# A change to a kernel

A Trainium2 kernel in Tile. Each change is traced through the code before it is run; then its result is given, and at the end why.

## The inputs

From the reference program:

~~~python
D_MODEL = 2048
BATCH = 1
SEQ = 1024
DEPTH = 1
DEC_BATCH = 1
DEC_SEQ = 512
PAST_LEN = 128
N_MEM = 256
DIL_PAIRS = ((128, 1), (512, 4), (2048, 16))
N_DIL = 3
A_HEADS = 4
A_HD = 128
A_WIDTH = A_HEADS * A_HD
B_HEADS = 8
Q_LORA = 512
KV_LORA = 512
D_NOPE = 128
D_ROPE = 64
D_V = 128
B_WIDTH = B_HEADS * D_V
ROPE_BASE = 10000.0
Q_BLOCK = 128
C_HEADS = 4
C_HD = 128
C_WIDTH = C_HEADS * C_HD
D_MIX = A_WIDTH + B_WIDTH + C_WIDTH
N_BUCKETS = 32
MAX_DISTANCE = 1024
EPS = 1e-6
NEG = -1e30
IN_SIZES = (N_DIL * A_WIDTH, A_WIDTH, A_WIDTH, A_WIDTH,
            Q_LORA, KV_LORA, D_ROPE, B_WIDTH,
            C_WIDTH, C_WIDTH)
D_IN = sum(IN_SIZES)
kernel_name = 'hybrid_dilated_mla_memory_encoder'
_drawn_inputs = setup_inputs
def setup_inputs(seed: int = 0) -> dict:
    key = jax.random.key(seed)
    ks = jax.random.split(key, 16)
    def w(k, shape, fan_in):
        return jax.random.normal(k, shape, jnp.float32) * (fan_in ** -0.5)
    def gain(k, dim):
        return 1.0 + 0.01 * jax.random.normal(k, (DEPTH, dim), jnp.float32)
    return {
        'x_prompt': jax.random.normal(ks[0], (BATCH, SEQ, D_MODEL), jnp.float32),
        'x_sample': jax.random.normal(ks[1], (DEC_BATCH, DEC_SEQ, D_MODEL), jnp.float32),
        'mem_prompt': jax.random.normal(ks[2], (BATCH, N_MEM, D_MODEL), jnp.float32),
        'mem_sample': jax.random.normal(ks[3], (DEC_BATCH, N_MEM, D_MODEL), jnp.float32),
        'pre_gain': gain(ks[4], D_MODEL),
        'w_in': w(ks[5], (DEPTH, D_MODEL, D_IN), D_MODEL),
        'q_gain': gain(ks[6], Q_LORA),
        'w_uq': w(ks[7], (DEPTH, Q_LORA, B_HEADS * (D_NOPE + D_ROPE)), Q_LORA),
        'kv_gain': gain(ks[8], KV_LORA),
        'w_ukv': w(ks[9], (DEPTH, KV_LORA, B_HEADS * (D_NOPE + D_V)), KV_LORA),
        'mem_gain': gain(ks[10], D_MODEL),
        'w_mem_kv': w(ks[11], (DEPTH, D_MODEL, 2 * C_WIDTH), D_MODEL),
        'w_out': w(ks[12], (DEPTH, D_MIX, D_MODEL), D_MIX),
        'post_gain': gain(ks[13], D_MODEL),
        'rel_bias': 0.5 * jax.random.normal(ks[14], (N_BUCKETS, N_DIL * A_HEADS), jnp.float32),
    }
def setup_inputs(seed=0):
    import zlib
    import numpy as np
    out = dict(_drawn_inputs(seed))
    spreads = {}
    factors = {'pre_gain': 4.446, 'q_gain': 8.0, 'kv_gain': 8.0, 'mem_gain': 8.0, 'post_gain': 7.833}
    for name, (base, spread) in spreads.items():
        noise = np.random.default_rng([zlib.crc32(name.encode()), seed]).standard_normal(out[name].shape)
        drawn = base * np.exp(spread * noise) if base else spread * noise
        out[name] = __import__('jax').numpy.asarray(drawn.astype(out[name].dtype))
    for name, factor in factors.items():
        out[name] = (out[name] * factor).astype(out[name].dtype)
    return out
~~~

## The kernel

This version passes the check below. Parts that the changes do not touch are left out, as marked.

~~~python
from contextlib import ExitStack
import numpy as np
import concourse.bass as bass
import concourse.tile as tile
from concourse import mybir
from concourse.masks import make_identity
from concourse._compat import with_exitstack
F32 = mybir.dt.float32
F32R = mybir.dt.float32r
AF = mybir.ActivationFunctionType
ALU = mybir.AluOpType
AX = mybir.AxisListType
# ... lines 13 to 16 left out
P = 128
D = 2048
NC_D = D // P
T_P, T_S = 1024, 512
NT = T_P + T_S
N_MEM = 256
EPS = 1e-6
A_SCALE = 128 ** -0.5
# ... lines 25 to 29 left out
REQS = ((0, T_P), (T_P, T_S))
C_AQ, C_AK, C_AV, C_AG = 0, 1536, 2048, 2560
C_CQ, C_CKV, C_KR, C_BG = 3072, 3584, 4096, 4160
C_XQ, C_XG = 5184, 5696
# ... lines 34 to 52 left out
        self.at = {}
    def put(self, step, fn, *args):
        self.at.setdefault(step, []).append((fn, args))
    def run(self, step):
        for fn, args in self.at.pop(step, []):
            fn(*args)
@with_exitstack
def hybrid_layer(ctx: ExitStack, tc: tile.TileContext, x_prompt, x_sample, mem_prompt, mem_sample,
# ... lines 61 to 63 left out
    w_in, w_uq, w_ukv, w_mem_kv, w_out = (w[0] for w in (w_in, w_uq, w_ukv, w_mem_kv, w_out))
    x_rows = lambda t: (x_prompt[0, t:t + P, :] if t < T_P else x_sample[0, t - T_P:t - T_P + P, :])
    y_rows = lambda t: (y_prompt[0, t:t + P, :] if t < T_P else y_sample[0, t - T_P:t - T_P + P, :])
    consts = ctx.enter_context(tc.tile_pool(name="consts", bufs=1))
    dram = ctx.enter_context(tc.tile_pool(name="scratch", bufs=1, space=DRAM))
    def pool(**kw):
        return tc.tile_pool(reuse_waits="tile", **kw)
    def scratch(name, shape):
        return dram.tile(list(shape), F32, name=name)
    qaT = [scratch(f"qaT{i}", (P, NT)) for i in range(12)]
    kaT = [scratch(f"kaT{i}", (P, NT)) for i in range(4)]
    agT = [scratch(f"agT{i}", (P, NT)) for i in range(4)]
    cT = {k: scratch(f"c{k}T", (512, NT)) for k in ("q", "kv")}
    krT = scratch("krT", (64, NT))
    ksT = scratch("ksT", (P, NT))
    bgT = [scratch(f"bgT{i}", (P, NT)) for i in range(8)]
    xqT = [scratch(f"xqT{i}", (2 * P, NT)) for i in range(4)]
    xgT = [scratch(f"xgT{i}", (P, NT)) for i in range(4)]
    va = scratch("va", (NT, 512))
# ... lines 83 to 94 left out
    ident = consts.tile([P, P], F32, name="ident")
# ... lines 96 to 99 left out
    nc.scalar.activation(warm, eps, AF.Copy, scale=2.0)
# ... lines 101 to 104 left out
    def f(ap):
        return ap.bitcast(F32)
    def f32r(ap):
        return ap.bitcast(F32R)
    low = ExitStack()
# ... lines 110 to 113 left out
    with ExitStack() as ph:
# ... lines 115 to 120 left out
        ep = ph.enter_context(pool(name="small", bufs=1))
        LEAD = 4
        steps, before, after = [], Timeline(), Timeline()
        def ring(name, *shape):
            return rp.tile([P] + list(shape), F32, tag="ring", name=name)
        def product_bank():
            return ps_m.tile([P, 512], F32, tag="m", name="m")
        def turn_bank():
            return ps_t.tile([P, 512], F32, tag="t", name="t")
        def stage():
            return sp.tile([P, 512], F32, tag="st", name="st")
        def store_parts(out, st, i):
            H = ep.tile([P, 512], F32R, tag="junk" + "vs"[i % 2], name="H")
# ... lines 134 to 137 left out
        def split_weights(shape, src, scale=1.0, engine=nc.vector):
            H = op.tile([P] + shape, F32R, tag="H", name="wH")
            L = op.tile([P] + shape, F32R, tag="L", name="wL")
            if scale == 1.0:
                nc.scalar.copy(H, src)
                engine.tensor_sub(L, src, f(H))
            else:
                nc.scalar.activation(H, src, AF.Copy, scale=scale)
                nc.vector.scalar_tensor_tensor(L, src, scale, f(H), op0=ALU.mult, op1=ALU.subtract)
            return H, L
# ... lines 148 to 159 left out
        def as_rows(rc, n, rr):
            pt = turn_bank()
            for i in range(n):
                nc.tensor.transpose(pt[:, P * i:P * i + P], rc[:, i:i + 1].to_broadcast([P, P]), ident)
            nc.vector.tensor_copy(rr[:, :P * n], pt[:, :P * n])
            return rr[:, :P * n]
        OPS = ("A11", "A12", "S3", "S2", "A22", "S1", "S4")
# ... lines 167 to 177 left out
        def mem_weights(col, k, c0=0, c1=4):
# ... lines 179 to 188 left out
        def mem_turn(c):
# ... lines 190 to 192 left out
            H, L = (t[:, c % 4, :] for t in mem["h", k])
            pt = turn_bank()
# ... lines 195 to 203 left out
        def mem_rows():
            mem["rr"] = as_rows(mem["rc"], 4, ep.tile([P, 512], F32, tag="sq", name="mrr"))
        def mem_step(col, c):
            def prep():
                engine = nc.gpsimd if MP[0] <= c + col // 32 < MP[1] else nc.vector
                mem["op"].append(split_weights([512], mem["w", col, c // 4][:, c % 4, :], engine=engine))
            def run():
                if c == 0:
                    mem["acc"] = [product_bank() for _ in range(4)]
                wH, wL = mem["op"].pop(0)
                hH, hL = (t[:, c % 4, :] for t in mem["h", c // 4])
                for j, a in enumerate(mem["acc"]):
                    s = slice(P * j, P * j + P)
                    for i, (w, h) in enumerate(((wH, hH), (wH, hL), (wL, hH))):
                        lhsT, rhs = (w[:, s], h) if col == 0 else (h[:, s], w)
                        nc.tensor.matmul(a, lhsT=lhsT, rhs=rhs, start=(c == 0 and i == 0),
                                         stop=(c == NC_D - 1 and i == 2))
# ... lines 221 to 225 left out
                    nc.vector.tensor_mul(st, a, mem["rr"])
                    out = mkT[j][:P], mkT[j][P:]
                else:
                    nc.vector.tensor_scalar(st, a, mem["rc"][:, j:j + 1], None, op0=ALU.mult)
                    out = mv[0, P * j:P * j + P], mv[1, P * j:P * j + P]
                before.put((20, 34)[col > 0] + j, store_parts, out, st, j)
        def load_other_gains():
            gains["pre"] = gain_columns("pre_c", pre_gain, NC_D)
            gains["q"] = gain_columns("q_c", q_gain, 4)
            gains["kv"] = gain_columns("kv_c", kv_gain, 4)
            gains["ones"] = ep.tile([P, 2], F32, name="ones")
# ... lines 237 to 244 left out
            before.put((3, 7, 10, 13)[k], mem_squares, k)
        before.put(2, load_other_gains)
        for c in range(NC_D):
            (after if c > 1 else before).put(c - (2 if c > 1 else LEAD), mem_turn, c)
        before.put(MI, mem_inverse)
        before.put(MI + 2, mem_rows)
        before.put(16, mem_leave, 0)
        before.put(32, mem_leave, 512)
        for col in (0, 512):
            for c in range(NC_D):
# ... lines 255 to 261 stand in the diff
            src = x_prompt[0, t0:t0 + 256] if t0 < T_P else x_sample[0, t0 - T_P:t0 - T_P + 256]
            nc.sync.dma_start(X[b, t, k], src[:, 1024 * k:1024 * k + 1024].rearrange("(i p) d -> p i d", p=P))
        def x_squares(b, t, k, i):
            if (b, t) not in ss:
                ss[b, t] = ep.tile([P, 2, 4], F32, tag="ss", name="ss", bufs=2)
            row_squares(X[b, t, k], [(i, 0, "s"), (i, 1, "v")], lambda i, j: ss[b, t][:, i, 2 * k + j:2 * k + j + 1])
        def x_inverse(b, t):
# ... lines 269 to 275 stand in the diff
                R[b, n] = place(n)
            pt = turn_bank()
            for j in range(2):
                for i in range(2):
                    nc.tensor.transpose(pt[:, P * (2 * j + i):P * (2 * j + i) + P],
                                        X[b, t, k][:, i, P * (c + j):P * (c + j) + P], ident)
            for j in range(2):
                nc.vector.scalar_tensor_tensor(R[b, n][:, c + j, :], pt[:, 256 * j:256 * j + 256],
                                               gains["pre"][:, 8 * k + c + j:8 * k + c + j + 1], rows[b, t],
# ... lines 285 to 293 stand in the diff
        def place_ring(n):
            return ring("h", 8, 256)
        SUMS = {"S3": ("A11", "A21", -1), "S1": ("A21", "A22", 1), "S2": ("A22", "S3", -1), "S4": ("A12", "S2", -1)}
        def half(b, n, i):
            return R[b, n][:, 4 * i:4 * i + 4, :]
        def combine(b, n, place, i, engine):
            x, y, sign = SUMS[n]
            out = half(b, place, i)
            (engine.tensor_add if sign > 0 else engine.tensor_sub)(out, half(b, x, i), half(b, y, i))
            if i:
                R[b, n] = R[b, place]
            elif n == "S3" or n == "S2":
                R[b, n] = R[b, place]
        def split_operand(b, n, i):
            if i == 0:
                A[b, n] = tuple(ap[n].tile([P, 8, 256], F32R, tag=n + x, name=n + x) for x in "HL")
# ... lines 310 to 342 stand in the diff
                T3[i] = ep.tile([P, 4, P], F32, tag="T3", name="T3", bufs=2)
                nc.gpsimd.tensor_sub(T3[i], block(1, 1, i), block(0, 1, i))
            def t1(i):
                nc.gpsimd.tensor_sub(block(0, 0, i), block(0, 1, i), block(0, 0, i))
            def t2(i):
# ... lines 348 to 360 stand in the diff
                    M[j] = product_bank()[:, :256]
                wH, wL = parts.pop((j, i))
                hH, hL = A[b, OPS[j]]
                for c in range(4):
                    for x, (w, h) in enumerate(((wH, hH), (wH, hL), (wL, hH))):
                        nc.tensor.matmul(M[j], lhsT=w[:, c, :], rhs=h[:, 4 * i + c, :], start=(i == c == x == 0),
                                         stop=(i == 1 and c == 3 and x == 2))
            t_1, t_2 = slice(0, 256), slice(256, 512)
            def leave(j):
                add, sub = nc.vector.tensor_add, nc.vector.tensor_sub
                if j == 0:
                    O[1] = dest(1)
                    nc.scalar.copy(O[1][:, t_1], M[0])
                elif j == 1:
                    O[0] = dest(0)
                    add(O[0][:, t_1], O[1][:, t_1], M[1])
                elif j == 3:
                    add(O[1][:, t_1], O[1][:, t_1], M[3])
                    add(O[0][:, t_2], O[1][:, t_1], M[2])
                elif j == 5:
                    add(O[1][:, t_1], O[1][:, t_1], M[5])
                    add(O[1][:, t_2], O[0][:, t_2], M[5])
                    sub(O[0][:, t_2], O[0][:, t_2], M[4])
                    finish(0, O[0])
# ... lines 385 to 405 stand in the diff
                before.put(t0 + 2 * j + 2, leave, j)
        def store(out, b, kind="copy"):
            def finish(n, st):
                c = slice(512 * b, 512 * b + 512)
                if kind == "parts":
                    return store_parts((out[n][:P, c], out[n][P:, c]), st, n)
                if kind == "silu":
                    nc.scalar.activation(st, st, AF.Silu)
                nc.sync.dma_start(out[n][:, c], st)
            return finish
        def store_tokens(b, col):
            got = {}
            def turn(i):
                pt = turn_bank().rearrange("p (q n) -> p q n", n=256)
                for q in range(2):
                    for n in range(2):
                        nc.tensor.transpose(pt[:, q, P * n:P * n + P], got[n][:, P * (2 * i + q):P * (2 * i + q) + P], ident)
                st = stage().rearrange("p (q n) -> p q n", n=256)
                nc.scalar.copy(st, pt)
                t0 = 512 * b + 256 * i
                nc.sync.dma_start(va[t0:t0 + 256, col:col + 256].rearrange("(q p) n -> p q n", p=P), st)
            def finish(n, st):
                got[n] = st
                if n:
                    for i in range(2):
                        before.put(now[0] + 2 + i, turn, i)
            return finish
        now = [0]
        def key_rope(b):
            t0 = len(steps)
            K, parts = {}, {}
            def load():
                K["w"] = ring("rw", NC_D, 64)
                nc.sync.dma_start(K["w"], w_in[:, C_KR:C_KR + 64].rearrange("(c p) n -> p c n", p=P))
            def change():
                nc.vector.tensor_sub(K["w"][:, 8:, :], K["w"][:, 8:, :], K["w"][:, :8, :])
            def prep(j, i):
                W = op.tile([P, 4, P], F32R, tag="H", name="rW")
                c = (0, 8, 8)[j] + 4 * i
                src = K["w"][:, c:c + 4, :]
                nc.scalar.copy(W[:, :, :64], src)
                nc.vector.tensor_sub(W[:, :, 64:], src, f(W[:, :, :64]))
                parts[j, i] = W
            def run(j, i):
                if j == i == 0:
                    K["acc"] = product_bank()
                W = parts.pop((j, i))
                for t, n in (((0, "A11"), (1, "S1")), ((0, "A12"),), ((1, "A22"),))[j]:
                    a = K["acc"][:, 256 * t:256 * t + 256]
                    hH, hL = A[b, n]
                    for c in range(4):
                        first, last = j == t == i == c == 0, (j, i, c) == (1 + t, 1, 3)
                        nc.tensor.matmul(a, lhsT=W[:, c, :], rhs=hH[:, 4 * i + c, :], start=first, stop=last,
                                         skip_group_check=True)
                        nc.tensor.matmul(a[:64], lhsT=W[:, c, :64], rhs=hL[:, 4 * i + c, :], start=False, stop=last,
                                         skip_group_check=True)
            def leave():
                low, st = stage()[:64], stage()[:64]
                nc.scalar.copy(low, K["acc"][64:])
                nc.vector.tensor_add(st, K["acc"][:64], low)
                nc.sync.dma_start(krT[:, 512 * b:512 * b + 512], st)
# ... lines 467 to 472 left out
        CR, SQ = {}, {}
        def low_rank(b, kind, u):
            def dest(n):
                if u == 0 and n == 1:
                    CR[kind] = ring("craw", 4, 512)
                return CR[kind][:, 2 * u + n, :]
            def finish(n, st):
                low_rank_square(kind, st, u == n == 0)
                if u == n == 1:
                    before.put(now[0] + 4, low_rank_sums, kind)
                    before.put(now[0] + 8, low_rank_norm, b, kind)
            return dest, finish
        def low_rank_square(kind, s, first):
            if first:
                SQ[kind] = ep.tile([P, 512], F32, tag="sq", name="sq")
                nc.scalar.activation(SQ[kind], s, AF.Square)
            else:
                s2 = ep.tile([P, 512], F32, tag="junks", name="s2")
                nc.scalar.activation(s2, s, AF.Square)
                nc.vector.tensor_add(SQ[kind], SQ[kind], s2)
        def low_rank_sums(kind):
            pc = turn_bank()
            for t in range(4):
                nc.tensor.matmul(pc[:, 2 * t:2 * t + 2], lhsT=SQ[kind][:, P * t:P * t + P], rhs=gains["ones"], start=True,
                                 stop=True)
            SQ[kind] = ep.tile([P, 4, 2], F32, tag="col", name="col", bufs=2)
            nc.scalar.activation(SQ[kind], pc[:, :8].rearrange("p (a b) -> p a b", b=2), AF.Sqrt, bias=eps, scale=1.0 / 512)
            nc.vector.reciprocal(SQ[kind], SQ[kind])
        def low_rank_norm(b, kind):
            pr = turn_bank()
            for i in range(4):
                nc.tensor.transpose(pr[:, P * i:P * i + P], SQ[kind][:, i, 0:1].to_broadcast([P, P]), ident)
            raw = CR[kind]
            for i in range(4):
# ... lines 507 to 512 stand in the diff
            BT["fl"] = ep.tile([P, P], F32, name="fl")
            BT["rb"], BT["oh"], BT["ub"] = t[:N_B, 0:12], t[:N_B, 16:406], t[:4, 512:512 + U_LEN]
            nc.sync.dma_start(BT["rb"], rel_bias)
            nc.sync.dma_start(BT["oh"], onehot)
            nc.sync.dma_start(BT["fl"], flip)
        def bias_rows(g):
            ub = BT["ub"]
            pu = turn_bank()
            nc.tensor.matmul(pu[:4, :130], lhsT=BT["rb"][:, 4 * g:4 * g + 4], rhs=BT["oh"][:, 130 * g:130 * g + 130],
                             start=True, stop=True)
# ... lines 523 to 525 left out
        def hankel(g, off, parts, w):
            u = u_rows[g]
            return bass.AP(tensor=u.tensor, offset=u.offset + off, ap=[[1, parts], [U_LEN, 4], [1, w]])
        kinds = ((0, P, 256), (1, P, 256), (2, 64, P), (2, 32, P))
        def bias_load(k):
            g, blk, w = kinds[k]
            t = ring("hk", 2, 4, 256)
# ... lines 533 to 541 left out
        def bias_turn(k, h):
# ... lines 543 to 548 left out
        def out_load(cb, c):
# ... lines 550 to 553 left out
            if c % 4 == 0:
                WOT[cb, "t3"] = ring("wo3", 4, 512)
        def out_sums(cb, c, i):
            lo, hi = slice(0, 512), slice(512, 1024)
            t, t3 = WOT[cb, c], WOT[cb, "t3"][:, c % 4, :]
            sub = nc.gpsimd.tensor_sub
            if i == 0:
                sub(t3, t[:, 1, hi], t[:, 0, hi])
            elif i == 1:
                sub(t[:, 0, lo], t[:, 0, hi], t[:, 0, lo])
            elif i == 2:
                sub(t[:, 0, hi], t[:, 1, hi], t[:, 0, lo])
            else:
                sub(t[:, 1, lo], t[:, 1, lo], t[:, 0, hi])
        def out_store(cb, c):
            t = WOT.pop((cb, c))
            for n, src in ((0, t[:, 0, :512]), (1, t[:, 0, 512:]), (3, t[:, 1, :512])):
                nc.sync.dma_start(WO[cb][n][:, 512 * c:512 * c + 512], src)
            if c % 4 == 3:
# ... lines 573 to 580 stand in the diff
                for k in range(2):
                    before.put(load, x_load, b, t, k)
                    for i in range(2):
                        before.put(squares + pace * (2 * k + i) // 4, x_squares, b, t, k, i)
                before.put(inverse, x_inverse, b, t)
                before.put(turn - (2 if kept else 1), x_spread, b, t)
                for k in range(2):
                    for c in range(0, 8, 2):
                        before.put(turn + pace * (8 * k + c) // 8, x_turn, b, t, k, c, place)
                    if kept:
                        before.put(turn + pace * (k + 1), h_store, b, QUARTERS[t][k], QUARTERS[t][k])
        def operands(b, t0, splits):
            for n in splits:
                for i in range(2):
                    before.put(t0 + splits[n] + i, split_operand, b, n, i)
        def sums(b, t0, at, places, pace):
            for n in at:
                for i in range(2):
                    before.put(t0 + at[n] + pace * i, combine, b, n, places[n], i, nc.vector)
        quarters(0, ((8, 10, 12, 15, 2), (10, 13, 15, 18, 2)), place_first, False)
# ... lines 601 to 659 stand in the diff
                now[0] = t
                before.run(t)
                while ready < min(n_steps, t + (2 if t < 20 else LEAD) + 1):
                    steps[ready][0]()
                    ready += 1
                if t >= 0:
                    steps[t][1]()
                after.run(t)
        now[0] = n_steps
        last_leave = lambda rest=before, at=n_steps: rest.run(at)
    with ExitStack() as ph:
# ... lines 671 to 675 left out
        def bank():
            return ps.tile([P, 512], F32, tag="acc", name="acc")
# ... lines 678 to 683 left out
                raw = lp.tile([P, 2, 512], F32, tag="craw", name="craw", bufs=2)
# ... lines 685 to 687 left out
        def split_c(kind, s, engine):
            H, L = halves(cp.tile([P, 2, 4, 512], F32R, tag="c", name="c"))
# ... lines 690 to 694 left out
        W, RAW = {}, {}
# ... lines 696 to 703 left out
        def split_w(key):
            H = lp.tile([P, 4, P], F32R, tag="sH", name="sH", bufs=2)
# ... lines 706 to 709 left out
        def up_block(kind, key, s, out, scale):
            wH, wL = W[key]
            H, L = CN[kind, s]
# ... lines 713 to 724 left out
            def leave():
                if key[0] == "qr":
                    return leave_rotated()
                st = sp.tile([P, 512], F32, tag="st", name="lst", bufs=2)
                if scale is None:
                    nc.vector.tensor_copy(st, a)
                else:
                    nc.vector.tensor_scalar(st, a, scale, None, op0=ALU.mult)
                nc.sync.dma_start(out[:, 512 * s:512 * s + 512], st)
            return leave
        rotated, TB, KR = [], [], {}
        def load_tables():
            for p0 in (0, 512):
                TB.append(tp.tile([P, 2, 512], F32, tag="vL", name="qrt", bufs=2))
# ... lines 739 to 741 left out
            st = sp.tile([P, 512], F32, tag="st", name="qrst", bufs=2)
            nc.vector.tensor_add(st, x[:, 0, :], x[:, 1, :])
            nc.sync.dma_start(out[:, 512 * s:512 * s + 512], st)
        def key_rope_fetch(s):
            x = vp.tile([P, 2, 512], F32, tag="vH", name="krx", bufs=3)
            src = krT[:, 512 * s:512 * s + 512]
# ... lines 748 to 752 left out
        def key_rope(s):
            x = KR.pop(s)
            nc.vector.tensor_mul(x, x, TB[s % 2])
            nc.vector.tensor_add(x[:, 0, :], x[:, 0, :], x[:, 1, :])
            H = f32r(x[:, 1, :])
            nc.scalar.copy(H, x[:, 0, :])
            nc.vector.tensor_sub(x[64:, 0, :], x[64:, 0, :], f(H[64:]))
            nc.scalar.copy(H[64:], x[64:, 0, :])
            nc.sync.dma_start(ksT[:, 512 * s:512 * s + 512], f(H))
# ... lines 762 to 769 left out
        def v_split(g):
            H = vp.tile([P, 4, 256], F32R, tag="vH", name="vH", bufs=3)
# ... lines 772 to 776 left out
        def v_block(g, t):
            wH, wL = W["v", g]
            H, L = CN["kv", t // 4]
# ... lines 780 to 786 left out
            def leave():
                st = sp.tile([P, 2, 256], F32, tag="st", name="lstv", bufs=2)
                nc.vector.tensor_copy(st, a.rearrange("p (a b) -> p a b", a=2))
                nc.sync.dma_start(vb[g][P * t:P * t + 2 * P, :].rearrange("(a p) e -> p a e", p=P), st)
# ... lines 791 to 834 left out
        def dil_plan(r, g):
            T = REQS[r][1]
# ... lines 837 to 855 left out
        QK, PR, ST = {}, {}, {}
# ... lines 857 to 914 left out
        def merge_rows(r, pair):
            T = REQS[r][1]
# ... lines 917 to 919 left out
            rows = qp.tile([P, T_P], F32, tag="rows", name="rows")[:, :T]
# ... lines 921 to 928 left out
        def merge_weights(r, pair):
            T = REQS[r][1]
# ... lines 931 to 991 left out
        OUT, ACC, XP, GT = {}, {}, {}, {}
# ... lines 993 to 1055 left out
        before, after = Timeline(), Timeline()
# ... lines 1057 to 1116 left out
    with ExitStack() as ph:
        kp = ph.enter_context(pool(name="kp", bufs=6))
        parts = {n: ph.enter_context(pool(name=f"parts_{n}", bufs=2 + (n == "v"))) for n in "kvqr"}
        xc = ph.enter_context(pool(name="xc", bufs=2))
        bp = ph.enter_context(pool(name="bp", bufs=2))
        def bank(tag, bufs=1):
# ... lines 1123 to 1141 left out
        def split(r, h, n, engine=nc.gpsimd):
            T = REQS[r][1]
            x = RW.pop((r, h, n))
            H = parts[n].tile([P, T_P], F32R, tag="H", name=n + "H")[:, :T]
            L = parts[n].tile([P, T_P], F32R, tag="L", name=n + "L")[:, :T]
# ... lines 1147 to 1180 left out
        def turn(u, kc):
            pp = bank("pp", 2)
            for qt in range(4):
                nc.tensor.transpose(pp[:, P * qt:P * qt + P], PT[u + (qt,)][:, P * kc:P * kc + P], ident)
            H = bp.tile([P, 512], F32R, tag="pH", name="pH", bufs=4)
            nc.scalar.copy(H, pp)
            return pp, H
# ... lines 1188 to 1191 left out
        O = {}
# ... lines 1193 to 1204 left out
                def leave():
                    c = slice(t0 + 512 * qb, t0 + 512 * qb + 512)
                    y = sp.tile([P, 512], F32, tag="y", name="y")
                    nc.vector.tensor_mul(y, o, GT.pop(u))
                    nc.sync.dma_start(yT[4 + h][:, c], y)
# ... lines 1210 to 1271 left out
        groups = [(r, h, qb) for r in range(2) for h in range(4) for qb in range(REQS[r][1] // 512)]
# ... lines 1273 to 1285 left out
        prep = Timeline()
        AT = ((-4, 1, 3, 5, 7), (-4, 0, 1, 2, 4))
# ... lines 1288 to 1294 left out
        first = 4 * next(i for i, u in enumerate(units) if u[0] == 1)
# ... lines 1296 to 1363 left out
        before, after = Timeline(), Timeline()
        A, RAW, WR, WS, BK, AT_, Z = {}, {}, {}, {}, {}, {}, {}
        S2 = gp.tile([P, 2 * NQ, 4], F32, name="zss")
# ... lines 1367 to 1375 left out
        def y_sum(out, x, y, c, sign=-1, at=None):
# ... lines 1377 to 1379 left out
        def y_split(n, slot, c, engine=nc.vector):
# ... lines 1381 to 1387 left out
            RAW["S2", c] = yp.tile([P, HT], F32, tag="y", name="y")
# ... lines 1389 to 1413 left out
        OPS = ("A11", "A12", "S3", "S1", "S2", "A22", "S4")
# ... lines 1415 to 1418 left out
                BK[q] = ps.tile([P, 512], F32, tag="acc", name="acc")
# ... lines 1420 to 1434 left out
                    Z["row", q] = slots[1].tile([P, 1536], F32, tag=f"s1{q}", name="row")
# ... lines 1436 to 1481 left out
                n, tiles = 1, [slots[1].tile([P, 1536], F32, tag=f"s1{6 + i}", name="row") for i in range(2)]
# ... lines 1483 to 1504 left out
            t = slots[2].tile([P, 3, 512], F32, tag=f"s2{6 + i}", name="rest")
# ... lines 1506 to 1508 left out
        def finish(q, own, split=False):
# ... lines 1510 to 1526 left out
        at = {x: i for i, x in enumerate(order)}
# ... lines 1528 to 1531 left out
        for i, (load, split) in enumerate(((9, 6), (8, 5), (7, 4), (6, 3), (5, 3), (4, 2), (3, 1), (3, 0))):
# ... lines 1533 to 1633 left out
~~~

## The check

Each version is built for the chip and then run in the instruction-level simulator with its race detector on. The run must end, and the outputs must be finite and agree with the reference within bounds. A version can fail by a data race, a semaphore race, a deadlock, NaN or inf, wrong values, a read of memory that it has not written, or a refusal by the build. The simulator fills memory that was never written with NaN and refuses most reads of bytes that still belong to an earlier tile. Tile gives a tile its slot at its first write; tiles of one tag take their slots in the order in which the code first writes them, while other ready work may be reordered; a deadlock over slots is found when the kernel is built.

## Change 1, to the kernel above

~~~diff
--- before.py
+++ after.py
@@ -255,7 +255,7 @@
                 steps.append(mem_step(col, c))
         X, R, A, ss, rc, rows = {}, {}, {}, {}, {}, {}
         QUARTERS = (("A11", "A12"), ("A21", "A22"))
-        hT = {(b, n): scratch(f"h{n}{b}", (P, D)) for b in (1, 2) for n in OPS + ("A21",)}
+        hT = {(b, n): scratch(f"h{n}{b}", (P, D)) for b in (1, 2) for n in ("A11", "A12", "A21", "A22")}
         def x_load(b, t, k):
             X[b, t, k] = ring("x", 2, 1024)
             t0 = 512 * b + 256 * t
@@ -269,7 +269,7 @@
             rc[b, t] = ep.tile([P, 2], F32, tag="rc", name="rc", bufs=2)
             inverse_rms(rc[b, t], ss[b, t])
         def x_spread(b, t):
-            rows[b, t] = as_rows(rc[b, t], 2, stage() if b else ep.tile([P, 512], F32, tag="T3", name="rr", bufs=2))
+            rows[b, t] = as_rows(rc[b, t], 2, stage() if b == 1 else ep.tile([P, 512], F32, tag="T3", name="rr", bufs=2))
         def x_turn(b, t, k, c, place):
             n = QUARTERS[t][k]
             if c == 0:
@@ -285,9 +285,6 @@
                                                op0=ALU.mult, op1=ALU.mult)
         def h_store(b, n, tile):
             nc.sync.dma_start(hT[b, n], R[b, tile].rearrange("p c t -> p (c t)"))
-        def h_load(b, n):
-            R[b, n] = ring("h", 8, 256)
-            nc.sync.dma_start(R[b, n].rearrange("p c t -> p (c t)"), hT[b, n])
         def place_first(n):
             tag = {"A11": "A22H", "A12": "A22L"}.get(n)
             return ap["A22"].tile([P, 8, 256], F32, tag=tag, name="h") if tag else place_ring(n)
@@ -310,33 +307,15 @@
             H, L = (t[:, 4 * i:4 * i + 4, :] for t in A[b, n])
             src = half(b, n, i)
             nc.scalar.copy(H, src)
-            (nc.gpsimd if b and (n, i) in LP else nc.vector).tensor_sub(L, src, f(H))
+            nc.vector.tensor_sub(L, src, f(H))
         SUMS_W = {}
         def pair(b, col, dest, finish, scale=1.0):
             t0 = len(steps)
-            if b == 0:
-                SUMS_W[col] = [scratch(f"w{n}{col}", (P, 8 * w)) for n, w in ((0, 256), (1, 256), (3, P))]
+            SUMS_W[col] = scratch(f"w{col}", (P, 16 * P))
             B, T3, M, O, parts = {}, {}, {}, {}, {}
             def load(k):
                 B[k] = ring("w", 8, 256)
                 nc.sync.dma_start(B[k], w_in[1024 * k:1024 * k + 1024, col:col + 256].rearrange("(c p) n -> p c n", p=P))
-            def store_sums(k):
-                if k < 2:
-                    nc.sync.dma_start(SUMS_W[col][k], B[k].rearrange("p c n -> p (c n)"))
-                else:
-                    for i in range(2):
-                        nc.sync.dma_start(SUMS_W[col][2][:, 512 * i:512 * i + 512], T3[i].rearrange("p c n -> p (c n)"))
-            def load_first():
-                B["first"] = ring("w", 16, P)
-                nc.sync.dma_start(B["first"], w_in[:, col:col + P].rearrange("(c p) n -> p c n", p=P))
-            def load_sums(k):
-                if k < 2:
-                    B[k] = ring("w", 8, 256)
-                    nc.sync.dma_start(B[k].rearrange("p c n -> p (c n)"), SUMS_W[col][k])
-                else:
-                    for i in range(2):
-                        T3[i] = ep.tile([P, 4, P], F32, tag="T3", name="T3", bufs=2)
-                        nc.sync.dma_start(T3[i].rearrange("p c n -> p (c n)"), SUMS_W[col][2][:, 512 * i:512 * i + 512])
             def block(k, n, i):
                 return B[k][:, 4 * i:4 * i + 4, P * n:P * n + P]
             def t3(i):
@@ -348,13 +327,14 @@
                 nc.gpsimd.tensor_sub(block(0, 1, i), block(1, 1, i), block(0, 0, i))
             def t4(i):
                 nc.gpsimd.tensor_sub(block(1, 0, i), block(0, 1, i), block(1, 0, i))
+            def store_t3():
+                for i in range(2):
+                    nc.sync.dma_start(SUMS_W[col][:, 512 * i:512 * i + 512], T3[i].rearrange("p c n -> p (c n)"))
+            def store_t4():
+                nc.sync.dma_start(SUMS_W[col][:, 1024:].rearrange("p (c n) -> p c n", n=P), B[1][:, :, :P])
             def prep(j, i):
-                if b and j < 2:
-                    src = B["first"][:, 8 * j + 4 * i:8 * j + 4 * i + 4, :]
-                elif j == 2:
-                    src = T3[i]
-                else:
-                    src = block(*((0, 0), (1, 0), None, (0, 1), (1, 0), (0, 0), (1, 1))[j], i)
+                src = (block(0, 0, i), block(1, 0, i), T3.get(i), block(0, 1, i), block(1, 0, i), block(0, 0, i),
+                       block(1, 1, i))[j]
                 parts[j, i] = split_weights([4, P], src, scale)
             def run(j, i):
                 if i == 0:
@@ -385,21 +365,15 @@
                 elif j == 6:
                     add(O[1][:, t_1], O[1][:, t_1], M[6])
                     finish(1, O[1])
-            if b == 0:
-                before.put(t0 - 10, load, 0)
-                before.put(t0 - 9, load, 1)
-                for i in range(2):
-                    before.put(t0 - 4 + i, t3, i)
-                    after.put(t0 - 4 + i, t1, i)
-                    after.put(t0 - 3 + i, t2, i)
-                    after.put(t0 - 1 + i, t4, i)
-                for k, at in ((2, 1), (0, 3), (1, 5)):
-                    after.put(t0 + at, store_sums, k)
-            else:
-                before.put(t0 - 12, load_first)
-                before.put(t0 - 9, load_sums, 2)
-                before.put(t0 - 7, load_sums, 0)
-                before.put(t0 - 5, load_sums, 1)
+            before.put(t0 - 10, load, 0)
+            before.put(t0 - 9, load, 1)
+            for i in range(2):
+                before.put(t0 - 4 + i, t3, i)
+                after.put(t0 - 4 + i, t1, i)
+                after.put(t0 - 3 + i, t2, i)
+                after.put(t0 - 1 + i, t4, i)
+            after.put(t0 + 1, store_t3)
+            after.put(t0 + 4, store_t4)
             for j in range(7):
                 for i in range(2):
                     steps.append((lambda j=j, i=i: prep(j, i), lambda j=j, i=i: run(j, i)))
@@ -507,6 +481,194 @@
                 nc.vector.scalar_tensor_tensor(raw[:, i, :], raw[:, i, :], gains[kind][:, i:i + 1], pr, op0=ALU.mult,
                                                op1=ALU.mult)
             nc.sync.dma_start(cT[kind][:, 512 * b:512 * b + 512].rearrange("(c p) t -> p c t", p=P), raw)
+        SLOT = (("A11", "A12"), ("S3", "S2"), ("A22", "S1"))
+        hY = {n: scratch(f"hy{n}", (P, 8 * 512)) for n in ("S1", "S3", "S4")}
+        krp = scratch("krp", (64, 512))
+        PARTS, Y = {}, {}
+        def big_load(n, i):
+            Y[n, i] = t = ring("h", 4, 512)
+            if n in hY:
+                nc.sync.dma_start(t.rearrange("p c t -> p (c t)"), hY[n][:, 2048 * i:2048 * i + 2048])
+                return
+            for u in range(2):
+                src = hT[int(n[1]), QUARTERS[u][int(n[2]) - 1]][:, 1024 * i:1024 * i + 1024]
+                nc.sync.dma_start(t[:, :, 256 * u:256 * u + 256], src.rearrange("p (c t) -> p c t", t=256))
+        def big_sum(n, x, y, place, i, sign=-1):
+            o = Y[place, i]
+            (nc.gpsimd.tensor_add if sign > 0 else nc.gpsimd.tensor_sub)(o, Y[x, i], Y[y, i])
+            Y[n, i] = o
+        def big_store(n, i):
+            nc.sync.dma_start(hY[n][:, 2048 * i:2048 * i + 2048], Y[n, i].rearrange("p c t -> p (c t)"))
+        def big_split(n, slot, i):
+            tag = SLOT[slot][i]
+            A["y", n, i] = H, L = tuple(ap[tag].tile([P, 4, 512], F32R, tag=tag + x, name=n + x) for x in "HL")
+            for c in (slice(0, 2), slice(2, 4)):
+                nc.scalar.copy(H[:, c, :], Y[n, i][:, c, :])
+                nc.vector.tensor_sub(L[:, c, :], Y[n, i][:, c, :], f(H[:, c, :]))
+        def big_part(name):
+            return ep.tile([P, 512], F32, tag="T3", name=name, bufs=2)
+        def big_pair(group, col, dest, finish, scale):
+            t0 = len(steps)
+            js = ((0, 1), (3, 5, 6), (2, 4))[group]
+            B, M, O, parts = {}, {}, {}, {}
+            if group == 0:
+                PARTS[col] = {n: scratch(f"m{n}{col}", (P, 512)) for n in "aUW"}
+            def load():
+                if group == 1:
+                    B["t"], B["b"] = ring("w", 8, 256), ring("w", 8, P)
+                    nc.sync.dma_start(B["t"], w_in[:1024, col:col + 256].rearrange("(c p) n -> p c n", p=P))
+                    nc.sync.dma_start(B["b"], w_in[1024:, col + P:col + 256].rearrange("(c p) n -> p c n", p=P))
+                    return
+                B["w"] = ring("w", 16, P)
+                nc.sync.dma_start(B["w"], SUMS_W[col].rearrange("p (c n) -> p c n", n=P) if group else
+                                  w_in[:, col:col + P].rearrange("(c p) n -> p c n", p=P))
+            def sum_1():
+                nc.gpsimd.tensor_sub(B["t"][:, :, :P], B["t"][:, :, P:], B["t"][:, :, :P])
+            def sum_2():
+                nc.gpsimd.tensor_sub(B["t"][:, :, P:], B["b"], B["t"][:, :, :P])
+            def prep(j, i):
+                c = slice(4 * i, 4 * i + 4)
+                if group == 1:
+                    src = B["t"][:, c, P:] if j == 3 else B["t"][:, c, :P] if j == 5 else B["b"][:, c, :]
+                else:
+                    k = 8 * js.index(j) + 4 * i
+                    src = B["w"][:, k:k + 4, :]
+                parts[j, i] = split_weights([4, P], src, scale)
+            def run(j, i):
+                if i == 0:
+                    M[j] = product_bank()
+                wH, wL = parts.pop((j, i))
+                hH, hL = A["y", OPS[j], i]
+                for c in range(4):
+                    for x, (w, h) in enumerate(((wH, hH), (wH, hL), (wL, hH))):
+                        nc.tensor.matmul(M[j], lhsT=w[:, c, :], rhs=h[:, c, :], start=(i == c == x == 0),
+                                         stop=(i == 1 and c == 3 and x == 2))
+            def part_load(n):
+                O[n] = stage() if n == "U" else big_part(n)
+                nc.sync.dma_start(O[n], PARTS[col][n])
+            def part_store(n):
+                nc.sync.dma_start(PARTS[col][n], O[n])
+            def out(b, n, other):
+                return dest(b, n) if dest and dest(b, n) is not None else other() if callable(other) else other
+            def leave(j):
+                add = nc.vector.tensor_add
+                if j == 0:
+                    O["a"] = stage()
+                    nc.scalar.copy(O["a"], M[0])
+                    part_store("a")
+                elif j == 1:
+                    st = out(1, 0, stage)
+                    add(st, O["a"], M[1])
+                    finish(1, 0, st)
+                elif j == 3:
+                    O["U"] = stage()
+                    add(O["U"], O["a"], M[3])
+                    part_store("U")
+                elif j == 5:
+                    O["W"] = stage()
+                    add(O["W"], O["U"], M[5])
+                    part_store("W")
+                elif j == 6:
+                    st = out(1, 1, O["a"])
+                    add(st, O["W"], M[6])
+                    finish(1, 1, st)
+                elif j == 2:
+                    st = out(2, 1, O["W"])
+                    add(st, O["W"], M[2])
+                    add(O["U"], O["U"], M[2])
+                    finish(2, 1, st)
+                else:
+                    st = out(2, 0, O["U"])
+                    nc.vector.tensor_sub(st, O["U"], M[4])
+                    finish(2, 0, st)
+            before.put(t0 - (8, 9, 8)[group], load)
+            if group == 1:
+                before.put(t0 - 6, sum_1)
+                before.put(t0 - 5, sum_2)
+                before.put(t0 - 2, part_load, "a")
+            elif group == 2:
+                before.put(t0 - 2, part_load, "W")
+                before.put(t0 - 1, part_load, "U")
+            for k, j in enumerate(js):
+                for i in range(2):
+                    steps.append((lambda j=j, i=i: prep(j, i), lambda j=j, i=i: run(j, i)))
+                before.put(t0 + 2 * k + 2, leave, j)
+        def big_tokens(col):
+            def turn(b, n, st):
+                pt = turn_bank()
+                for q in range(4):
+                    nc.tensor.transpose(pt[:, P * q:P * q + P], st[:, P * q:P * q + P], ident)
+                rows = stage()
+                nc.scalar.copy(rows, pt)
+                c = col + P * n
+                nc.sync.dma_start(va[512 * b:512 * b + 512, c:c + P].rearrange("(q p) n -> p q n", p=P),
+                                  rows.rearrange("p (q n) -> p q n", n=P))
+            def finish(b, n, st):
+                before.put(now[0] + 1, turn, b, n, st)
+            return None, finish
+        def big_low_rank(kind, u):
+            row = lambda n: slice(P * (2 * u + n), P * (2 * u + n) + P)
+            def dest(b, n):
+                if (b, n) == (1, 0):
+                    return None
+                if u == 0 and n == 1 and ("y", kind, b) not in CR:
+                    CR["y", kind, b] = CR[kind] = ap["S4"].tile([P, 4, 512], F32, tag="S4" + ("H" if kind == "q" else "L"),
+                                                               name="craw")
+                    if b == 1:
+                        for k in (0, 2):
+                            nc.sync.dma_start(CR[kind][:, k, :], cT[kind][P * k:P * k + P, 512:1024])
+                return CR[kind][:, 2 * u + n, :]
+            def finish(b, n, st):
+                if (b, n) == (1, 0):
+                    nc.sync.dma_start(cT[kind][row(0), 512:1024], st)
+                elif u == 1 and n == (b == 1):
+                    for i in range(4):
+                        before.put(now[0] + 1 + i // 2, low_rank_square, kind, CR[kind][:, i, :], i == 0)
+                    before.put(now[0] + 5, low_rank_sums, kind)
+                    before.put(now[0] + 8, low_rank_norm, b, kind)
+            return dest, finish
+        def big_key_rope(group):
+            t0 = len(steps)
+            K, parts = {}, {}
+            js = ((0, "A11"), (1, "A12")), ((0, "S1"),), ((2, "A22"),)
+            def load():
+                K["w"] = ring("rw", NC_D, 64)
+                nc.sync.dma_start(K["w"], w_in[:, C_KR:C_KR + 64].rearrange("(c p) n -> p c n", p=P))
+            def change():
+                nc.vector.tensor_sub(K["w"][:, 8:, :], K["w"][:, 8:, :], K["w"][:, :8, :])
+            def prep(j, i):
+                W = op.tile([P, 4, P], F32R, tag="H", name="rW")
+                c = (0, 8, 8)[j] + 4 * i
+                src = K["w"][:, c:c + 4, :]
+                nc.scalar.copy(W[:, :, :64], src)
+                nc.vector.tensor_sub(W[:, :, 64:], src, f(W[:, :, :64]))
+                parts[j, i] = W
+            def run(j, n, i):
+                first, last = (j, n, i) == js[group][0] + (0,), (j, n, i) == js[group][-1] + (1,)
+                if first:
+                    K["acc"] = product_bank()
+                W = parts.pop((j, i))
+                hH, hL = A["y", n, i]
+                for c in range(4):
+                    nc.tensor.matmul(K["acc"], lhsT=W[:, c, :], rhs=hH[:, c, :], start=first and c == 0,
+                                     stop=last and c == 3, skip_group_check=True)
+                    nc.tensor.matmul(K["acc"][:64], lhsT=W[:, c, :64], rhs=hL[:, c, :], start=False,
+                                     stop=last and c == 3, skip_group_check=True)
+            def leave():
+                low, st = stage()[:64], stage()[:64]
+                nc.scalar.copy(low, K["acc"][64:])
+                nc.vector.tensor_add(st, K["acc"][:64], low)
+                if group == 2:
+                    nc.sync.dma_start(low, krp)
+                    nc.vector.tensor_add(st, st, low)
+                nc.sync.dma_start(krp if group == 1 else krT[:, 512 * (1 + group // 2):512 * (2 + group // 2)], st)
+            before.put(t0 - 10, load)
+            if group == 2:
+                before.put(t0 - 6, change)
+            for j, n in js[group]:
+                for i in range(2):
+                    steps.append((lambda j=j, i=i: prep(j, i), lambda j=j, n=n, i=i: run(j, n, i)))
+            before.put(len(steps) + 1, leave)
         BT = {}
         def bias_fetch():
             t = ring("brow", D)
@@ -573,8 +735,6 @@
                 nc.sync.dma_start(WO[cb][2][:, 512 * c - 1536:512 * c + 512], WOT[cb, "t3"].rearrange("p c n -> p (c n)"))
         WOT = {}
         AT={"A11": 2, "A12": 4, "S3": 6, "S2": 8, "A22": 13, "S1": 15, "S4": 17}
-        LP=(("A12",1),("S3",1),("S2",1),("A22",1),("S1",1))
-        AL={"A11": -5, "A12": -3, "S3": 0, "S2": 2, "A22": 8, "S1": 9, "S4": 11}
         def quarters(b, at, place, kept):
             for t in range(2):
                 load, squares, inverse, turn, pace = at[t]
@@ -601,59 +761,74 @@
         sums(0, 0, {"S3": 22, "S1": 24, "S2": 25, "S4": 27}, {"S3": "A11", "S1": "A21", "S2": "A11", "S4": "A12"},
              1)
         operands(0, 0, {"A11": 19, "A12": 20, "S3": 23, "S2": 26, "S1": 28, "S4": 32, "A22": 35})
-        for b in range(3):
-            start = len(steps)
-            plain = lambda n: stage()
-            for u in range(2):
-                pair(b, C_CQ + 256 * u, *low_rank(b, "q", u))
-                if u == 0:
-                    key_rope(b)
-            for u in range(2):
-                pair(b, C_CKV + 256 * u, *low_rank(b, "kv", u))
-            for u in range(6):
-                pair(b, C_AQ + 256 * u, plain, store(qaT[2 * u:2 * u + 2], b), -A_SCALE)
-            for u in range(2):
-                pair(b, C_XQ + 256 * u, plain, store(xqT[2 * u:2 * u + 2], b, "parts"), A_SCALE)
-            for u in range(2):
-                pair(b, C_AV + 256 * u, plain, store_tokens(b, 256 * u))
-            for u in range(2):
-                pair(b, C_AG + 256 * u, plain, store(agT[2 * u:2 * u + 2], b, "silu"))
-            for u in range(4):
-                pair(b, C_BG + 256 * u, plain, store(bgT[2 * u:2 * u + 2], b, "silu"))
-            for u in range(2):
-                pair(b, C_XG + 256 * u, plain, store(xgT[2 * u:2 * u + 2], b, "silu"))
-            for u in range(2):
-                pair(b, C_AK + 256 * u, plain, store(kaT[2 * u:2 * u + 2], b))
-            end = len(steps)
-            if b == 0:
-                s = start + 6 + 14 * 5
-                before.put(s, bias_fetch)
-                for g in range(3):
-                    before.put(s + 7 + 2 * g, bias_rows, g)
-                for k in range(4):
-                    before.put(s + 14 + 14 * k, bias_load, k)
-                    for h in range(4):
-                        before.put(s + 20 + 14 * k + h, bias_turn, k, h)
-            if b == 2:
-                for i in range(16):
-                    s = start + 20 + 18 * i
-                    before.put(s, out_load, i // 8, i % 8)
-                    for k in range(4):
-                        before.put(s + 7 + 2 * k, out_sums, i // 8, i % 8, k)
-                    before.put(s + 15, out_store, i // 8, i % 8)
-            if b < 2:
-                quarters(b + 1, [(s, s + 5, s + 9, s + 14, 4) for s in (end - 9 * 14, end - 6 * 14)], place_ring, True)
-                s = end - 56
-                HL, HC, HS, pace = ((6,7,8,20),(12,16,20,26),(16,20,24,30),2)
-                for n, at in zip(("A11", "A21", "A22", "A12"), HL):
-                    before.put(s + at, h_load, b + 1, n)
-                places = {"S3": "A11", "S1": "A21", "S2": "A22", "S4": "A12"}
-                sums(b + 1, s, dict(zip(places, HC)), places, pace)
-                for n, at in zip(places, HS):
-                    before.put(s + at, h_store, b + 1, n, places[n])
-                for n, at in AL.items():
-                    before.put(end - 14 + at, h_load, b + 1, n)
-                operands(b + 1, end - 14, AT)
+        plain = lambda n: stage()
+        start = len(steps)
+        for u in range(2):
+            pair(0, C_CQ + 256 * u, *low_rank(0, "q", u))
+            if u == 0:
+                key_rope(0)
+        for u in range(2):
+            pair(0, C_CKV + 256 * u, *low_rank(0, "kv", u))
+        rest = []
+        for c, n, scale, out, kind in ((C_AQ, 6, -A_SCALE, qaT, "copy"), (C_XQ, 2, A_SCALE, xqT, "parts"), (C_AV, 2, 1.0, None, ""),
+                                       (C_AG, 2, 1.0, agT, "silu"), (C_BG, 4, 1.0, bgT, "silu"), (C_XG, 2, 1.0, xgT, "silu"),
+                                       (C_AK, 2, 1.0, kaT, "copy")):
+            for u in range(n):
+                col = c + 256 * u
+                if out is None:
+                    pair(0, col, plain, store_tokens(0, 256 * u), scale)
+                    rest.append((col, *big_tokens(256 * u), scale))
+                else:
+                    ends = [store(out[2 * u:2 * u + 2], b, kind) for b in range(3)]
+                    pair(0, col, plain, ends[0], scale)
+                    rest.append((col, None, lambda b, n, st, ends=ends: ends[b](n, st), scale))
+        end = len(steps)
+        s = start + 6 + 14 * 5
+        before.put(s, bias_fetch)
+        for g in range(3):
+            before.put(s + 7 + 2 * g, bias_rows, g)
+        for k in range(4):
+            before.put(s + 14 + 14 * k, bias_load, k)
+            for h in range(4):
+                before.put(s + 20 + 14 * k + h, bias_turn, k, h)
+        quarters(1, [(s, s + 5, s + 9, s + 14, 6) for s in (end - 10 * 14, end - 6 * 14)], place_ring, True)
+        for n, slot, i, load, split in (("A11", 0, 0, 17, 11), ("A11", 0, 1, 15, 8), ("A12", 1, 0, 12, 5), ("A12", 1, 1, 10, 2)):
+            before.put(end - load, big_load, n, i)
+            before.put(end - split, big_split, n, slot, i)
+        groups = []
+        for g in range(3):
+            groups.append(len(steps))
+            for k, u in enumerate((0, 1, 0, 1)):
+                kind = ("q", "kv")[k // 2]
+                big_pair(g, (C_CQ, C_CKV)[k // 2] + 256 * u, *big_low_rank(kind, u), 1.0)
+                if k == 0:
+                    big_key_rope(g)
+            for a in rest:
+                big_pair(g, *a)
+        g0, g1, g2 = groups
+        quarters(2, [(s, s + 4, s + 11, s + 14, 8) for s in (g0 + 4, g0 + 26)], place_ring, True)
+        for i in range(2):
+            s = g0 + 60 + 16 * i
+            for n in ("A11", "A21", "A22", "A12"):
+                before.put(s + 3 * (n == "A12"), big_load, n, i)
+            before.put(s + 3, big_sum, "S3", "A11", "A21", "A11", i)
+            before.put(s + 4, big_store, "S3", i)
+            before.put(s + 5, big_sum, "S1", "A21", "A22", "A21", i, 1)
+            before.put(s + 6, big_store, "S1", i)
+            before.put(s + 7, big_sum, "S2", "A22", "S3", "A22", i)
+            before.put(s + 9, big_sum, "S4", "A12", "S2", "A12", i)
+            before.put(s + 10, big_split, "S2", 2, i)
+            before.put(s + 11, big_store, "S4", i)
+        for g, n, slot, i, load, split in ((g1, "S1", 0, 0, 10, 3), (g1, "S1", 0, 1, 9, 2), (g1, "S4", 1, 0, 7, 1), (g1, "S4", 1, 1, 5, -1),
+                                           (g2, "S3", 2, 0, 11, 5), (g2, "S3", 2, 1, 10, 4), (g2, "A22", 0, 0, 8, 2), (g2, "A22", 0, 1, 6, 0)):
+            before.put(g - load, big_load, n, i)
+            before.put(g - split, big_split, n, slot, i)
+        for i in range(16):
+            s = g1 + 8 + 8 * i
+            before.put(s, out_load, i // 8, i % 8)
+            for k in range(4):
+                before.put(s + 3 + k, out_sums, i // 8, i % 8, k)
+            before.put(s + 7, out_store, i // 8, i % 8)
         n_steps, ready = len(steps), 0
         with tc.manual_schedule(engines=IN_ORDER):
             for t in range(-LEAD, n_steps):
~~~

### Trace

**1. Hunks in order.**
- `hT`: four names per block; DRAM only.
- `x_spread`: block 2 rows move from `stage()` to tag `T3`.
- `h_load` removed; `split_operand` always subtracts on Vector.
- `pair`: runs for block 0 only. `SUMS_W[col]` becomes one (P, 2048) scratch, with `store_t3` and `store_t4`.
- New: `big_load/sum/store/split/part`, `big_pair`, `big_tokens`, `big_low_rank`, `big_key_rope`. They touch, among others, tags `ring`, `T3`, `st`, `sq`, the `ap` tags, `ps_m` banks, and scratches `hy*`, `krp`, `m*`.
- `LP` and `AL` removed.
- Main loop: block 0, then three groups over blocks 1 and 2 as 512-token halves.

**2. Is the output algebra kept?** Old values: `O[0]` t1 = M0+M1. U = M0+M3, W = U+M5. `O[1]` t1 = W+M6, `O[1]` t2 = W+M2, `O[0]` t2 = U+M2-M4. New: (1,0) = a+M1, (1,1) = W+M6, (2,1) = W+M2, and (2,0) = `O["U"]` after `add(O["U"], O["U"], M[2])`, minus M4. They are equal, with block 1 as t1 and block 2 as t2.

**3. Moving operands.** `big_load("A21", i)` reads `hT[2, QUARTERS[u][0]]` columns 1024i onward, which is four chunks of 256 tokens, into tokens 256u. The first digit is the block and the second the feature half. The sums are S3=A11-A21, S1=A21+A22, S2=A22-S3, S4=A12-S2, as in `SUMS`. S3 overwrites the A11 tile, yet A21 and A22 are still intact when S1 reads them.

**4. Weights.** Group 0 takes `w_in[:, col:col+P]`: j=0 gets chunks 0..7, j=1 chunks 8..15. In group 1, `sum_1` gives w01-w00 (old t1), and `sum_2` gives w11 minus that (old t2). j=6 reads `B["b"]` = w11. Group 2: `store_t3` writes columns 0..1023 and `store_t4` 1024..2047 from `B[1][:, :, :P]`. `8 * js.index(j) + 4 * i` gives 0,4 for j=2 and 8,12 for j=4. t4 is issued at after t0-1 and t0, the store at t0+4. `prep(1,1)` reads the original w10 at t0-1 before `after`. `T3.get(i)` for j=2 is prepared at t0 and t0+1, after `t3` at t0-4 and t0-3.

**5. Operand slots overwritten early?** Each pair has 4, 6, 4 steps. With 24 pairs, g1=g0+4·24+4=g0+100 and g2=g1+6·24+2=g1+146.
- Before g0: tag A11 is last read at step end-13 and resplit at end-11. A12: end-11, then end-8. S3: end-9, then end-5. S2: end-7, then end-2.
- At g1: A11 halves are last read at g1-4 and g1-3; S1 is split at g1-3 and g1-2, before that step's run. A12: g1-2 and g1-1; S4 split at g1-1 and g1+1. S4 is first needed at g1+4.
- At g2: S2 halves end at g2-6 and g2-5; S3 split at g2-5 and g2-4. S1 ends at g2-4 and g2-3; A22 split at g2-2 and g2, used from g2+2.
Every release precedes the new first write in code order.

**6. Data before loads.** The last block 1 `h_store` is at end-84+14+12 = end-58; its first load is end-17. The last block 2 store is g0+26+14+16 = g0+56; its load is g0+60. `hY` S1 is stored by g0+82, loaded at g1-10 = g0+90. S4: stored by g0+87, loaded g0+93.

**7. Could `ring` run out?** Its `bufs` line is left out. A likely floor follows from the passing code. At s+20 of block 0, four h tiles are live (A11 until s+22, A21, A22, A12). Four w tiles are also live, since that is t0+6 with windows [t0-10,t0+7] and [t0-9,t0+9] at period 14. So eight tiles are live at once in code order. New peaks:
- block 0 with quarters(1), s+18: 2 x + 1 h + 4 w = 7.
- group 0, second x load: 4 plus 2 w = 6.
- g0+63: 4 h + 2 w = 6.
- g1-5: 4 h + 1 old w + 2 new w = 7. g1-4: 4 + 2 + `rw` = 7. g1-1: 2 h + 2 + 1 + 2 = 7.
- middle of group 1: 4 w, then the `wo` and `wo3` tiles, taken as ring tiles since part of `out_load` is left out: 6.
- g2-11: S3, `wo`, `wo3`, 4 w = 7.
All stay under 8.

**8. `T3` and `st`.** Group 1 loads "a" at t0-2 into `T3`; last reader is at t0+6 (token turn t0+7), and the third tile comes at t0+10. Two slots suffice. Group 2 "W": load t0-2, used t0+2, turn t0+3, third load t0+6. Block 2 rows use `T3` only in group 0, when no other `T3` is allocated. Live `st` tiles: group 2 has U, the next U and turned rows: 3. The passing code already holds two outputs, turned rows and the next pair's `O[1]` around t0+16, so at least 3 exist.

**9. `big_low_rank`.** `out` calls `dest` twice; the key `("y", kind, b)` makes the second call return the same tile. `dest(1,0)` is None, so group 0 stores rows 0 and 256 of `cT`; the group 1 tile loads k=0 and k=2 back. k=1 and 3 are written by (1,1) for u=0 and 1. For block 2, (2,1) at u=0 creates the tile before (2,0) uses it. The last finish is (1,1) or (2,0) with u=1, which `n == (b == 1)` selects. Squares at +1 and +2, sums +5, norm +8. The kv square comes at least 9 steps after q's finish, so the one-slot `sq` is free. Tags S4H/S4L hold 8 KiB, the size of the old halves, and block 0's S4 is done by end-1.

**10. `big_key_rope`.** Block 1: W0·A11+W1·A12 in one bank. Block 2: W0·S1 goes to `krp`, then (W1-W0)·A22 is added: W0·A21+W1·A22. `change` at t0-6 precedes the prep at t0-4. Is the accumulation sound with `start=False` on `[:64]`? The first matmul covers all 128 partitions and 512 columns with start; the Trainium skill's PSUM page says later flagless writes then add. The output is 512 fp32, one bank.

**11. Engine legality.** GpSimd `tensor_sub`/`tensor_add` touch SBUF only. Each Vector add has at most one PSUM input. `krp` goes by DMA into `low`, ordered by tracked dependencies.

**12. The tail.** The last `leave(4)` falls at n_steps and runs via `last_leave` after `ep` closes. It reads `O["U"]`, a `stage()` tile, and M[4]. The old last leave used the same two pools. The "W" tile in `ep` is finished at t0+2. The caller of `last_leave` is left out; the pending store merely moves from `kaT[3]` to `kaT[2]`.

**13. Names.** `AL`, `LP` and `h_load` have no printed reader left. The `ends=ends` default binds each store. `rows` in `big_tokens` is local to `turn`.

**14. Weighing.** No fault was found. The riskiest new access is the reuse of operand slots at g1, where S1 is split one step after A11's last read; the table entries `(g1, "S1", 0, 0, 10, 3)` and `(g1, "S1", 0, 1, 9, 2)` close it. Residual risk lies in unseen pool depths. The forecast is a pass.

Verdict before the run: it passes the check (chance of passing: 84 in 100).

### Result

The version passed the check. It also gave the right result on a Trainium2 chip.

## Why change 1 passed

A near version read memory that it had not written, or went out of bounds:

~~~text
RuntimeError: Attempt to read data for sbuf tensor ss_8231 (id: 1098) accessed memory that's potentially conflicting with
  - ss_5339 (line 266, id: 708)
~~~

From that version to this one:

~~~diff
--- before.py
+++ after.py
@@ -807,7 +807,7 @@
                 big_pair(g, *a)
         g0, g1, g2 = groups
-        quarters(2, [(s, s + 4, s + 7, s + 10, 8) for s in (g0 + 6, g0 + 28)], place_ring, True)
+        quarters(2, [(s, s + 4, s + 11, s + 14, 8) for s in (g0 + 4, g0 + 26)], place_ring, True)
         for i in range(2):
-            s = g0 + 54 + 16 * i
+            s = g0 + 60 + 16 * i
             for n in ("A11", "A21", "A22", "A12"):
                 before.put(s + 3 * (n == "A12"), big_load, n, i)
~~~

The spot closest to breaking is the statistics tile `ss` for block 2. Its squares run at `squares + pace * (2 * k + i) // 4`. With pace 8 these fall at squares+0, +2, +4 and +6, and each call writes two of the eight columns. `x_inverse` reads the whole tile, so it must be issued after the fourth call.

In the near version squares start at s+4, so the calls fall at s+4, s+6, s+8 and s+10, but the inverse is at s+7. The columns for k=1 are then unwritten in the new tile, and with `bufs=2` the slot still holds an older `ss`. The message names `ss_8231` against `ss_5339`; likely these are `ss[2, 0]` and `ss[1, 0]`.

The passing line uses `s + 11` for the inverse, one step after the last call, with `x_spread` at s+12. Block 1 uses pace 6: squares at s+5, s+6, s+8 and s+9, inverse at s+9, with the squares put on the timeline first.

The later turn ends block 2's last `h_store` at g0+56, and the first `big_load` is at g0+60. The deciding rule, that the simulator refuses most reads of bytes that still belong to an earlier tile, comes from the check's text, and the message shows this read refused.

The trace in hindsight. The forecast was right. Step 7 is false in two of its counts, neither of which harms the forecast. At s+18 of block 0 with `quarters(1, ...)`, which is t0+4 of a pair, only three w tiles are live, because `load(1)` of the next pair comes at t0+5. That makes 6, and the 7 comes at s+20 with one x, two h and four w tiles. At g2-11 the `B["t"]` tile of the pair at g2-12 was last read by the prep issued at g2-13, so three w tiles are live and the total is 6. Steps 5 and 6 carried it: the operand slot hand-overs at g1 and g2, and the DRAM stores before their loads, recount as stated. The trace never ran `x_squares` against `x_inverse` with pace 8, the place where the near version failed; step 6 used only the `h_store` end of the same `quarters(2, ...)` call. Step 7 rested on an unseen `ring` depth. Its floor of 8, like the 3 for `st` in step 8, counts tiles live in code order in the passing code; that does not prove the depth, since a first write may also wait for a slot. Step 12 rested on a left-out caller; the pass settles these points for this version's build and simulator run.

To carry over. When a change alters the `pace` of a spread-out producer, compute the step of its last call and check that every whole-tile reader is issued after it, as with `x_squares` and `x_inverse` here.
